# A change to a kernel

A Trainium2 kernel in Tile. Each change is traced through the code before it is run; then its result is given, and at the end why.

## The reference

~~~python
import jax, jax.numpy as jnp
from jax import lax
import numpy as np
D_MODEL = 1024
BATCH = 1
SEQ = 1024
DEPTH = 1
DEC_BATCH = 1
DEC_SEQ = 256
PAST_LEN = 128
N_MIXERS = 2
CONV_WIDTH = 3
MLSTM_HEADS = 8
QK_DIM = D_MODEL // (2 * MLSTM_HEADS)
V_DIM = D_MODEL // MLSTM_HEADS
QK_W = MLSTM_HEADS * QK_DIM
MLSTM_PROJ = 2 * QK_W + 2 * D_MODEL + 4 * MLSTM_HEADS
CHUNK = 128
D_FF = -(-8 * D_MODEL // (3 * 256)) * 256
EPS = 1e-6
kernel_name = "hybrid_conv_mlstm_bidir_encoder"
def rms_norm(x, g):
    xf = x.astype(jnp.float32)
    y = xf * lax.rsqrt(jnp.mean(xf * xf, axis=-1, keepdims=True) + EPS)
    return (y * g.astype(jnp.float32)).astype(x.dtype)
def short_conv_mixer(x, w_in, conv_w, w_out):
    S = x.shape[1]
    b, c, v = jnp.split(x @ w_in, 3, axis=-1)
    u = c * v
    pad = CONV_WIDTH // 2
    up = jnp.pad(u, ((0, 0), (pad, pad), (0, 0)))
    conv = sum(up[:, j:j + S] * conv_w[j] for j in range(CONV_WIDTH))
    return (b * conv) @ w_out
def mlstm_chunkwise(q, k, v, log_i, log_f):
    Bn, H, S, dk = q.shape
    dv = v.shape[-1]
    nc = S // CHUNK
    def to_chunks(a):
        return jnp.moveaxis(a.reshape((Bn, H, nc, CHUNK) + a.shape[3:]), 2, 0)
    xs = tuple(map(to_chunks, (q, k, v, log_i, log_f)))
    lower = jnp.tril(jnp.ones((CHUNK, CHUNK), dtype=bool))
    def step(carry, xs_c):
        C, n, m = carry
        qb, kb, vb, ib, fb = xs_c
        bcum = jnp.cumsum(fb, axis=-1)
        dmat = bcum[..., :, None] - bcum[..., None, :] + ib[..., None, :]
        dmat = jnp.where(lower, dmat, -jnp.inf)
        m_inter = bcum + m[..., None]
        m_t = jnp.maximum(m_inter, jnp.max(dmat, axis=-1))
        w_intra = jnp.exp(dmat - m_t[..., None])
        w_inter = jnp.exp(m_inter - m_t)
        scores = jnp.einsum('bhtd,bhsd->bhts', qb, kb) * w_intra
        num = (jnp.einsum('bhts,bhsv->bhtv', scores, vb)
               + w_inter[..., None] * jnp.einsum('bhtd,bhdv->bhtv', qb, C))
        den = jnp.sum(scores, axis=-1) + w_inter * jnp.einsum('bhtd,bhd->bht', qb, n)
        h = num / jnp.maximum(jnp.abs(den), jnp.exp(-m_t))[..., None]
        b_last = bcum[..., -1]
        d_last = b_last[..., None] - bcum + ib
        m_new = jnp.maximum(b_last + m, jnp.max(d_last, axis=-1))
        w_s = jnp.exp(d_last - m_new[..., None])
        decay = jnp.exp(b_last + m - m_new)
        C_new = decay[..., None, None] * C + jnp.einsum('bhs,bhsd,bhsv->bhdv', w_s, kb, vb)
        n_new = decay[..., None] * n + jnp.einsum('bhs,bhsd->bhd', w_s, kb)
        return (C_new, n_new, m_new), h
    init = (jnp.zeros((Bn, H, dk, dv), jnp.float32),
            jnp.zeros((Bn, H, dk), jnp.float32),
            jnp.zeros((Bn, H), jnp.float32))
    _, hs = lax.scan(step, init, xs)
    return jnp.moveaxis(hs, 0, 2).reshape(Bn, H, S, dv)
def mlstm_mixer(x, w_in, b_gate, norm_g, w_out):
    Bn, S, _ = x.shape
    H = MLSTM_HEADS
    proj = x @ w_in
    q, k, v, o, gates = jnp.split(
        proj, [QK_W, 2 * QK_W, 2 * QK_W + D_MODEL, 2 * QK_W + 2 * D_MODEL], axis=-1)
    def heads(a, d):
        return a.reshape(Bn, S, H, d).transpose(0, 2, 1, 3).astype(jnp.float32)
    qh = heads(q, QK_DIM) * (QK_DIM ** -0.5)
    kh = heads(k, QK_DIM)
    vh = heads(v, V_DIM)
    g = (gates.astype(jnp.float32) + b_gate.astype(jnp.float32)).transpose(0, 2, 1)
    i_f, f_f, i_b, f_b = jnp.split(g, 4, axis=1)
    h_fwd = mlstm_chunkwise(qh, kh, vh, i_f, jax.nn.log_sigmoid(f_f))
    flip = lambda a: jnp.flip(a, axis=2)
    h_bwd = flip(mlstm_chunkwise(flip(qh), flip(kh), flip(vh), flip(i_b),
                                 flip(jax.nn.log_sigmoid(f_b))))
    h = h_fwd + h_bwd
    h = h * lax.rsqrt(jnp.mean(h * h, axis=-1, keepdims=True) + EPS)
    h = h.transpose(0, 2, 1, 3).reshape(Bn, S, D_MODEL) * norm_g.astype(jnp.float32)
    h = (jax.nn.sigmoid(o.astype(jnp.float32)) * h).astype(x.dtype)
    return h @ w_out
def swiglu(x, w_in, w_out):
    gate, up = jnp.split(x @ w_in, 2, axis=-1)
    return (jax.nn.silu(gate) * up) @ w_out
def trunk(x, norms, conv_w_in, conv_w, conv_w_out,
          mlstm_w_in, mlstm_b_gate, mlstm_norm, mlstm_w_out, ffn_w_in, ffn_w_out):
    for i in range(DEPTH):
        j = i // N_MIXERS
        h = rms_norm(x, norms[i, 0])
        if i % N_MIXERS == 0:
            mix = short_conv_mixer(h, conv_w_in[j], conv_w[j], conv_w_out[j])
        else:
            mix = mlstm_mixer(h, mlstm_w_in[j], mlstm_b_gate[j], mlstm_norm[j], mlstm_w_out[j])
        x = x + rms_norm(mix, norms[i, 1])
        h = rms_norm(x, norms[i, 2])
        x = x + rms_norm(swiglu(h, ffn_w_in[i], ffn_w_out[i]), norms[i, 3])
    return x
def setup_inputs(seed: int = 0) -> dict:
    key = jax.random.key(seed)
    ks = jax.random.split(key, 16)
    n_conv = (DEPTH + N_MIXERS - 1) // N_MIXERS
    n_ml = DEPTH // N_MIXERS
    H = MLSTM_HEADS
    nrm = lambda k, s, scale: jax.random.normal(k, s, jnp.float32) * scale
    gb = jax.random.normal(ks[7], (n_ml, 4 * H), jnp.float32)
    gate_offset = jnp.concatenate([jnp.zeros((H,)), 3.0 * jnp.ones((H,)),
                                   jnp.zeros((H,)), 3.0 * jnp.ones((H,))]).astype(jnp.float32)
    return {
        "x_prompt": nrm(ks[0], (BATCH, SEQ, D_MODEL), 1.0),
        "x_sample": nrm(ks[1], (DEC_BATCH, DEC_SEQ, D_MODEL), 1.0),
        "norms": 1.0 + nrm(ks[2], (DEPTH, 4, D_MODEL), 0.05),
        "conv_w_in": nrm(ks[3], (n_conv, D_MODEL, 3 * D_MODEL), D_MODEL ** -0.5),
        "conv_w": nrm(ks[4], (n_conv, CONV_WIDTH, D_MODEL), CONV_WIDTH ** -0.5),
        "conv_w_out": nrm(ks[5], (n_conv, D_MODEL, D_MODEL), D_MODEL ** -0.5),
        "mlstm_w_in": nrm(ks[6], (n_ml, D_MODEL, MLSTM_PROJ), D_MODEL ** -0.5),
        "mlstm_b_gate": gate_offset + 0.3 * gb,
        "mlstm_norm": 1.0 + nrm(ks[8], (n_ml, D_MODEL), 0.05),
        "mlstm_w_out": nrm(ks[9], (n_ml, D_MODEL, D_MODEL), D_MODEL ** -0.5),
        "ffn_w_in": nrm(ks[10], (DEPTH, D_MODEL, 2 * D_FF), D_MODEL ** -0.5),
        "ffn_w_out": nrm(ks[11], (DEPTH, D_FF, D_MODEL), D_FF ** -0.5),
    }
def reference(x_prompt, x_sample, norms, conv_w_in, conv_w, conv_w_out,
              mlstm_w_in, mlstm_b_gate, mlstm_norm, mlstm_w_out, ffn_w_in, ffn_w_out):
    y_prompt = trunk(x_prompt, norms, conv_w_in, conv_w, conv_w_out,
                     mlstm_w_in, mlstm_b_gate, mlstm_norm, mlstm_w_out, ffn_w_in, ffn_w_out)
    y_sample = trunk(x_sample, norms, conv_w_in, conv_w, conv_w_out,
                     mlstm_w_in, mlstm_b_gate, mlstm_norm, mlstm_w_out, ffn_w_in, ffn_w_out)
    return (y_prompt, y_sample)
_drawn_inputs = setup_inputs
def setup_inputs(seed=0):
    import zlib
    import numpy as np
    out = dict(_drawn_inputs(seed))
    spreads = {}
    factors = {}
    for name, (base, spread) in spreads.items():
        noise = np.random.default_rng([zlib.crc32(name.encode()), seed]).standard_normal(out[name].shape)
        drawn = base * np.exp(spread * noise) if base else spread * noise
        out[name] = __import__('jax').numpy.asarray(drawn.astype(out[name].dtype))
    for name, factor in factors.items():
        out[name] = (out[name] * factor).astype(out[name].dtype)
    return out
~~~

## The kernel

This version passes the check below.

~~~python
from contextlib import ExitStack
import concourse.bass as bass
import concourse.tile as tile
from concourse import mybir
from concourse._compat import with_exitstack
from concourse.masks import make_identity
F32 = mybir.dt.float32
F32R = mybir.dt.float32r
AF = mybir.ActivationFunctionType
ALU = mybir.AluOpType
P = 128
D = 1024
KD = D // P
H = D // 2
SEQ_P, SEQ_S = 1024, 256
T = SEQ_P + SEQ_S
NT = T // P
F = 2816
KF = F // P
EPS = 1e-6
CH = [(0, 512), (512, 512), (1024, 256)]
GROUPS = [[2 * j, 2 * j + 1] for j in range(9)] + [[18, 19, 20, 21]]
@with_exitstack
def encoder_kernel(ctx: ExitStack, tc: tile.TileContext, xT, x, g0T, gB, cwT, w1, w2, w3, w4, out_p, out_s):
    nc = tc.nc
    PS = bass.MemoryType.PSUM
    const = ctx.enter_context(tc.tile_pool(name="const", bufs=1))
    tmp = ctx.enter_context(tc.tile_pool(name="tmp", bufs=3))
    raws = ctx.enter_context(tc.tile_pool(name="raws", bufs=2))
    ring = ctx.enter_context(tc.tile_pool(name="ring", bufs=3))
    big = ctx.enter_context(tc.tile_pool(name="big", bufs=1))
    ps = ctx.enter_context(tc.tile_pool(name="ps", bufs=8, space=PS))
    dram = ctx.enter_context(tc.tile_pool(name="dram", bufs=1, space=bass.MemoryType.DRAM))
    nhalf = const.tile([P, 4], F32, tag="nhalf", name="nhalf")
    nc.vector.memset(nhalf, -0.5)
    g0 = const.tile([P, KD], F32, tag="g0", name="g0")
    nc.scalar.dma_start(g0, g0T)
    warm = const.tile([P, 4], F32, tag="warm", name="warm")
    nc.scalar.activation(warm, nhalf, AF.Copy)
    cw = const.tile([P, 3, KD], F32, tag="cw", name="cw")
    ident = const.tile([P, P], F32, tag="ident", name="ident")
    make_identity(nc, ident)
    x1d = dram.tile([NT, P, D], F32, tag="x1d", name="x1d")
    def f32(ap):
        return ap.bitcast(F32)
    def split(hi, lo, src):
        nc.scalar.activation(hi, src, AF.Copy)
        nc.vector.tensor_tensor(out=lo, in0=src, in1=f32(hi), op=ALU.subtract)
    def new_ps(name):
        return ps.tile([P, 512], F32, tag="mm", name=name)
    order = []
    for d in range(KD):
        order += [("w1", s * KD + d) for s in (1, 2, 0)]
    order += [("w2", k) for k in range(KD)]
    for f in range(KF):
        order += [("w3", f), ("w3", KF + f)]
        for grp in GROUPS:
            if f == min(grp[-1] + 1, KF - 1):
                order += [("w4", k) for k in grp]
    pos = {key: i for i, key in enumerate(order)}
    srcs = {"w1": w1, "w2": w2, "w3": w3, "w4": w4}
    raw_tiles, w_tiles, home = {}, {}, {}
    state = {"raw": 0, "split": 0}
    def load_raw(i):
        kind, a = order[i]
        raw_tiles[i] = raws.tile([P, D], F32, tag="raw", name=f"raw{i}")
        nc.sync.dma_start(raw_tiles[i], srcs[kind][a])
    def ensure(i):
        i = min(i, len(order) - 1)
        while state["raw"] <= min(i + 1, len(order) - 1):
            load_raw(state["raw"])
            state["raw"] += 1
        while state["split"] <= i:
            s = state["split"]
            if order[s] in home:
                hi, lo = home[order[s]](s)
            else:
                hi = ring.tile([P, D], F32R, tag="wh", name=f"wh{s}")
                lo = ring.tile([P, D], F32R, tag="wl", name=f"wl{s}")
            split(hi, lo, raw_tiles.pop(s))
            w_tiles[s] = (hi, lo)
            state["split"] += 1
    def mm_feat(outs, wt, xs):
        hi, lo = wt
        for k in range(KD):
            sl = slice(k * P, (k + 1) * P)
            for j, (w, part) in enumerate(((hi, 0), (hi, 1), (lo, 0))):
                for o, c, n in outs:
                    nc.tensor.matmul(
                        o[:, :n], w[:, sl], xs(c, k, part),
                        start=k == 0 and j == 0, stop=k == KD - 1 and j == 2,
                    )
    def mm_tok(outs, xs, wts, wide=True):
        for k, (hi, lo) in enumerate(wts):
            for j, (part, w) in enumerate(((0, hi), (0, lo), (1, hi))):
                for h, o in enumerate(outs):
                    nc.tensor.matmul(
                        o, xs(k, part), w[:, h * H : (h + 1) * H] if wide else w,
                        start=k == 0 and j == 0, stop=k == len(wts) - 1 and j == 2,
                    )
            yield k
    def rstd(dst, sums, n):
        nc.vector.tensor_scalar(out=dst, in0=sums, scalar1=1.0 / D, scalar2=EPS, op0=ALU.mult, op1=ALU.add)
        nc.gpsimd.tensor_tensor(out=dst, in0=dst, in1=nhalf[:, :n], op=ALU.pow)
    def small(n, name):
        return tmp.tile([P, 4], F32, tag="small", name=name, bufs=8)[:, :n]
    def bigtile(c, part, dt, name):
        return big.tile([P, KD, CH[c][1]], dt, tag=f"b{part}{c}", name=name)
    z = {}
    with tc.tile_pool(name="ph1", bufs=1) as ph:
        ones = ph.tile([P, P], F32, tag="ones", name="ones")
        nc.vector.memset(ones, 1.0)
        UW = T + 4
        u = ph.tile([P, UW], F32, tag="u", name="u")
        for col in (0, SEQ_P + 1, SEQ_P + 2, UW - 1):
            nc.vector.memset(u[:, col : col + 1], 0.0)
        r1 = ph.tile([P, T], F32, tag="r1", name="r1")
        r2 = ph.tile([P, T], F32, tag="r2", name="r2")
        def u_off(t):
            return 1 + t if t < SEQ_P else 3 + t
        xts, h1 = [], []
        def load_x(c, k0, k1):
            t0, n = CH[c]
            if k0 == 0:
                xts.append(bigtile(c, "h", F32, f"xt{c}"))
            nc.sync.dma_start(xts[c][:, k0:k1], xT[k0:k1, :, t0 : t0 + n].rearrange("k p t -> p k t"))
        stage = bigtile(1, "l", F32, "stage")
        wd = w1.rearrange("(s d) p (k c) -> d k p s c", s=3, k=KD)
        for k in range(KD):
            load_x(0, k, k + 1)
            nc.sync.dma_start(stage[:, k, : 3 * P].rearrange("p (s c) -> p s c", s=3), wd[0, k])
        nc.sync.dma_start(cw, cwT)
        for i in range(3):
            w_tiles[i] = tuple(
                ring.tile([P, D], F32R, tag=f"w{part}", name=f"w{part}{i}") for part in "hl"
            )
        state["raw"] = state["split"] = 3
        def split_x(c, ks=range(KD)):
            n = CH[c][1]
            if ks[0] == 0:
                h1.append(
                    tuple(ph.tile([P, KD, n], F32R, tag=f"h{part}{c}", name=f"h{part}{c}") for part in "hl")
                )
            hh, hl = h1[c]
            for k in ks:
                s = g0[:, k : k + 1]
                nc.scalar.activation(hh[:, k], xts[c][:, k], AF.Copy, scale=s)
                nc.vector.scalar_tensor_tensor(
                    out=hl[:, k], in0=xts[c][:, k], scalar=s, in1=f32(hh[:, k]),
                    op0=ALU.mult, op1=ALU.subtract,
                )
        sums = {}
        def sumsq_x(c):
            n = CH[c][1]
            sq = bigtile(c, "l", F32, f"sq{c}")
            sums[c] = sq[:, 0]
            for k in range(KD):
                nc.scalar.activation(sq[:, k], xts[c][:, k], AF.Square)
                if k:
                    nc.vector.tensor_tensor(out=sq[:, 0], in0=sq[:, 0], in1=sq[:, k], op=ALU.add)
        dgs = {}
        def stats_a(c):
            q = CH[c][1] // P
            st = new_ps(f"st{c}")
            for i in range(q):
                nc.tensor.matmul(
                    st[:, i : i + 1], sums[c][:, i * P : (i + 1) * P], ones[:, 0:1], start=True, stop=True
                )
            r = small(q, f"rx{c}")
            rstd(r, st[:, :q], q)
            dg = tmp.tile([P, 512], F32, tag="tb", name=f"dg{c}")
            for i in range(q):
                nc.vector.tensor_scalar(
                    out=dg[:, i * P : (i + 1) * P], in0=ident, scalar1=r[:, i : i + 1], scalar2=None,
                    op0=ALU.mult,
                )
            dgs[c] = dg
        def stats_b(c):
            t0, n = CH[c]
            bc = new_ps(f"bc{c}")
            nc.tensor.matmul(bc[:, :n], ones, dgs[c][:, :n], start=True, stop=True)
            a = r1[:, t0 : t0 + n]
            nc.scalar.activation(a, bc[:, :n], AF.Copy)
            nc.scalar.activation(r2[:, t0 : t0 + n], bc[:, :n], AF.Square)
        hx = lambda c, k, part: h1[c][part][:, k, :]
        pt, tb, cs = {}, {}, {}
        def mm1(d, s, chunks):
            outs = []
            for c in chunks:
                pt[s, c] = new_ps(f"p{s}{d}_{c}")
                outs.append((pt[s, c], c, CH[c][1]))
            mm_feat(outs, w_tiles[pos["w1", s * KD + d]], hx)
        def evac_c(d, c):
            t0, n = CH[c]
            cs[c] = tmp.tile([P, 512], F32, tag="ta", name=f"cs{d}_{c}")
            nc.vector.tensor_tensor(
                out=cs[c][:, :n], in0=pt[1, c][:, :n], in1=r2[:, t0 : t0 + n], op=ALU.mult
            )
        def evac_v(d, c):
            t0, n = CH[c]
            uo = u_off(t0)
            nc.vector.tensor_tensor(
                out=u[:, uo : uo + n], in0=cs[c][:, :n], in1=pt[2, c][:, :n], op=ALU.mult
            )
        def conv(d, c):
            t0, n = CH[c]
            uo = u_off(t0) - 1
            tb[c] = tmp.tile([P, 512], F32, tag="tb", name=f"tb{d}_{c}")
            t = tb[c][:, :n]
            nc.scalar.activation(t, u[:, uo : uo + n], AF.Copy, scale=cw[:, 0, d : d + 1])
            for j in (1, 2):
                nc.vector.scalar_tensor_tensor(
                    out=t, in0=u[:, uo + j : uo + j + n], scalar=cw[:, j, d : d + 1], in1=t,
                    op0=ALU.mult, op1=ALU.add,
                )
            nc.vector.tensor_tensor(out=t, in0=t, in1=r1[:, t0 : t0 + n], op=ALU.mult)
        def evac_b(d, c):
            n = CH[c][1]
            if c not in z:
                z[c] = tuple(bigtile(c, part, F32R, f"z{part}{c}") for part in "hl")
            zt = tmp.tile([P, 512], F32, tag="ta", name=f"zt{d}_{c}")
            nc.vector.tensor_tensor(out=zt[:, :n], in0=tb[c][:, :n], in1=pt[0, c][:, :n], op=ALU.mult)
            split(z[c][0][:, d], z[c][1][:, d], zt[:, :n])
        for s in (1, 2, 0):
            pt[s, 0] = new_ps(f"p{s}0_0")
        for k in range(KD):
            split_x(0, [k])
            for i in range(3):
                hi, lo = w_tiles[i]
                sl = slice(k * P, (k + 1) * P)
                src = (1, 2, 0)[i] * P
                split(hi[:, sl], lo[:, sl], stage[:, k, src : src + P])
            for i, s in enumerate((1, 2, 0)):
                hi, lo = w_tiles[i]
                sl = slice(k * P, (k + 1) * P)
                for j, (w, part) in enumerate(((hi, 0), (hi, 1), (lo, 0))):
                    nc.tensor.matmul(
                        pt[s, 0], w[:, sl], hx(0, k, part),
                        start=k == 0 and j == 0, stop=k == KD - 1 and j == 2,
                    )
        load_x(1, 0, 4)
        load_x(1, 4, 8)
        load_x(2, 0, 8)
        split_x(1)
        sumsq_x(0)
        mm1(0, 1, [1])
        stats_a(0)
        split_x(2)
        mm1(0, 2, [1])
        stats_b(0)
        evac_c(0, 0)
        evac_v(0, 0)
        sumsq_x(1)
        mm1(0, 0, [1])
        stats_a(1)
        mm1(0, 1, [2])
        stats_b(1)
        evac_c(0, 1)
        evac_v(0, 1)
        sumsq_x(2)
        conv(0, 0)
        evac_b(0, 0)
        mm1(0, 2, [2])
        ensure(3)
        stats_a(2)
        mm1(0, 0, [2])
        stats_b(2)
        evac_c(0, 2)
        evac_v(0, 2)
        ensure(4)
        for c in (1, 2):
            conv(0, c)
            evac_b(0, c)
        for d in range(1, KD):
            for s in (1, 2, 0):
                ensure(pos["w1", s * KD + d] + 2)
                mm1(d, s, range(3))
                for c in range(3):
                    {1: evac_c, 2: evac_v, 0: evac_b}[s](d, c)
                if s == 2:
                    for c in range(3):
                        conv(d, c)
    h2 = {}
    with tc.tile_pool(name="ph2", bufs=1) as ph:
        for k in range(3, KD):
            home["w2", k] = lambda s: (
                ph.tile([P, D], F32R, tag=f"w2h{s}", name=f"w2h{s}"),
                ph.tile([P, D], F32R, tag=f"w2l{s}", name=f"w2l{s}"),
            )
        for key in (("w3", 0), ("w3", KF)):
            home[key] = lambda s: (
                ph.tile([P, D], F32R, tag=f"w3h{s}", name=f"w3h{s}"),
                ph.tile([P, D], F32R, tag=f"w3l{s}", name=f"w3l{s}"),
            )
        gb = []
        for i in (0, 1):
            gb.append(ph.tile([P, D], F32, tag=f"gb{i}", name=f"gb{i}"))
            nc.sync.dma_start(gb[i], gB[i].partition_broadcast(P))
        hts = {}
        def sumsq(parts, name):
            acc = small(2, name)
            for h, src in enumerate(parts):
                junk = tmp.tile([P, 512], F32, tag="ta", name=f"j_{name}_{h}")
                nc.scalar.activation(junk, src, AF.Square, accum_out=acc[:, h : h + 1])
            tot = small(1, name + "t")
            nc.vector.tensor_tensor(out=tot, in0=acc[:, 0:1], in1=acc[:, 1:2], op=ALU.add)
            rstd(tot, tot, 1)
            return tot
        def halves(ap):
            return [ap[:, :H], ap[:, H:]]
        def transposes(i):
            c = min(i // 4, 2)
            if c not in h2:
                h2[c] = tuple(bigtile(c, part, F32R, f"h2{part}{c}") for part in "hl")
            t0 = i * P - CH[c][0]
            for q in range(2):
                o = new_ps(f"tr{i}_{q}")
                for k in range(4):
                    nc.tensor.transpose(
                        o[:, k * P : (k + 1) * P], hts[i][:, (4 * q + k) * P : (4 * q + k + 1) * P], ident
                    )
                ov = o.rearrange("p (k t) -> p k t", k=4)
                split(
                    h2[c][0][:, 4 * q : 4 * q + 4, t0 : t0 + P],
                    h2[c][1][:, 4 * q : 4 * q + 4, t0 : t0 + P],
                    ov,
                )
        ensure(pos["w2", KD - 1])
        w2t = [w_tiles[pos["w2", k]] for k in range(KD)]
        mx = {}
        def mm2(*tiles):
            runs = []
            for i in tiles:
                mx[i] = [new_ps(f"mx{i}_{h}") for h in range(2)]
                c = min(i // 4, 2)
                t0 = i * P - CH[c][0]
                xs = lambda k, part, c=c, t0=t0: z[c][part][:, k, t0 : t0 + P]
                runs.append(mm_tok(mx[i], xs, w2t))
            for _ in zip(*runs):
                pass
        for i in range(NT):
            xt = ph.tile([P, D], F32, tag="xt", name=f"x{i}", bufs=2)
            nc.sync.dma_start(xt, x[i])
            if i == 0:
                mm2(0, 1)
            elif i > 1:
                mm2(i)
            o = mx.pop(i)
            r = sumsq(o, f"n1_{i}")
            x1 = ph.tile([P, D], F32, tag="x1", name=f"x1_{i}", bufs=2)
            for h in range(2):
                sl = slice(h * H, (h + 1) * H)
                nc.vector.scalar_tensor_tensor(
                    out=x1[:, sl], in0=o[h], scalar=r, in1=gb[0][:, sl], op0=ALU.mult, op1=ALU.mult
                )
            nc.vector.tensor_tensor(out=x1, in0=x1, in1=xt, op=ALU.add)
            nc.sync.dma_start(x1d[i], x1)
            r = sumsq(halves(x1), f"n2_{i}")
            hts[i] = ph.tile([P, D], F32, tag="ht", name=f"ht{i}", bufs=3)
            nc.vector.scalar_tensor_tensor(
                out=hts[i], in0=x1, scalar=r, in1=gb[1], op0=ALU.mult, op1=ALU.mult
            )
            if i > 1:
                transposes(i - 2)
            if i >= NT - 3:
                ensure(pos["w3", 0] + i - (NT - 3))
        xs2 = lambda c, k, part: h2[c][part][:, k, :]
        ig, iu = pos["w3", 0], pos["w3", KF]
        outs0 = {(s, c): new_ps(f"f0{s}_{c}") for s in (0, 1) for c in (0, 1)}
        mm_feat([(outs0[0, c], c, 512) for c in (0, 1)], w_tiles[ig], xs2)
        transposes(NT - 2)
        transposes(NT - 1)
        mm_feat([(outs0[1, c], c, 512) for c in (0, 1)], w_tiles[iu], xs2)
        for s in (0, 1):
            outs0[s, 2] = new_ps(f"f0{s}_2")
            mm_feat([(outs0[s, 2], 2, 256)], w_tiles[(ig, iu)[s]], xs2)
    with tc.tile_pool(name="ph3", bufs=1) as ph:
        yacc = [ph.tile([P, D], F32, tag=f"y{i}", name=f"y{i}") for i in range(NT)]
        acts = {}
        for k in range(KF - 2):
            home["w4", k] = lambda s: (
                ph.tile([P, D], F32R, tag="w4h", name=f"w4h{s}", bufs=2),
                ph.tile([P, D], F32R, tag="w4l", name=f"w4l{s}", bufs=2),
            )
        def act_evac(f, outs):
            ah = ph.tile([P, T], F32R, tag="ah", name=f"ah{f}", bufs=4)
            al = ph.tile([P, T], F32R, tag="al", name=f"al{f}", bufs=4)
            acts[f] = (ah, al)
            for c, (t0, n) in enumerate(CH):
                sl = tmp.tile([P, 512], F32, tag="ta", name=f"sl{f}_{c}")
                nc.scalar.activation(sl[:, :n], outs[0, c][:, :n], AF.Silu)
                a = tmp.tile([P, 512], F32, tag="tb", name=f"a{f}_{c}")
                nc.vector.tensor_tensor(out=a[:, :n], in0=sl[:, :n], in1=outs[1, c][:, :n], op=ALU.mult)
                split(ah[:, t0 : t0 + n], al[:, t0 : t0 + n], a[:, :n])
        def ffn_in(f):
            outs = {}
            for s in (0, 1):
                i = pos["w3", s * KF + f]
                ensure(i + 2)
                for c in range(3):
                    outs[s, c] = new_ps(f"f{f}{s}_{c}")
                mm_feat([(outs[s, c], c, CH[c][1]) for c in range(3)], w_tiles[i], xs2)
            act_evac(f, outs)
        def ffn_out(grp):
            last = grp[-1] == KF - 1
            ensure(pos["w4", grp[-1]] + 2)
            wts = [w_tiles[pos["w4", k]] for k in grp]
            if last:
                load_last()
            for i in range(NT):
                y = yacc[i]
                xs = lambda k, part: acts[grp[k]][part][:, i * P : (i + 1) * P]
                if last and i == NT - 1:
                    finish(i - 1)
                    finish_end(i, xs, wts)
                    break
                o = [new_ps(f"o{grp[0]}_{i}_{h}") for h in range(2)]
                for _ in mm_tok(o, xs, wts):
                    pass
                for h in range(2):
                    sl = slice(h * H, (h + 1) * H)
                    if grp[0] == 0:
                        nc.scalar.activation(y[:, sl], o[h], AF.Copy)
                    else:
                        nc.vector.tensor_tensor(out=y[:, sl], in0=y[:, sl], in1=o[h], op=ALU.add)
                if last and i:
                    finish(i - 1)
        tail = {}
        def load_last():
            parts = []
            for c, part in ((0, "h"), (0, "l"), (1, "h")):
                t = bigtile(c, part, F32, f"last{part}{c}").rearrange("p k t -> p (k t)")
                parts += [t[:, j * D : (j + 1) * D] for j in range(4)]
            tail["g3"] = parts[0]
            nc.sync.dma_start(parts[0], gB[2].partition_broadcast(P))
            for i in range(NT):
                tail[i] = parts[1 + i]
                nc.sync.dma_start(tail[i], x1d[i])
            tail["yg"] = parts[1 + NT]
        def out_row(i):
            return out_p[i] if i < SEQ_P // P else out_s[i - SEQ_P // P]
        def finish(i):
            y, g3, xr = yacc[i], tail["g3"], tail[i]
            r = sumsq(halves(y), f"n3_{i}")
            nc.vector.scalar_tensor_tensor(out=y, in0=y, scalar=r, in1=g3, op0=ALU.mult, op1=ALU.mult)
            nc.vector.tensor_tensor(out=y, in0=y, in1=xr, op=ALU.add)
            nc.sync.dma_start(out_row(i), y)
        def finish_end(i, xs, wts):
            y, g3, xr, yg = yacc[i], tail["g3"], tail[i], tail["yg"]
            blocks = [slice(0, H), slice(H, H + H // 2), slice(H + H // 2, D)]
            acc = small(4, "n3e")
            for b, sl in enumerate(blocks):
                o = new_ps(f"oe{b}")[:, : sl.stop - sl.start]
                for _ in mm_tok([o], xs, [[w[:, sl] for w in hl] for hl in wts], wide=False):
                    pass
                nc.vector.tensor_tensor(out=y[:, sl], in0=y[:, sl], in1=o, op=ALU.add)
                junk = tmp.tile([P, 512], F32, tag="ta", name=f"je{b}")
                nc.scalar.activation(
                    junk[:, : sl.stop - sl.start], y[:, sl], AF.Square, accum_out=acc[:, b : b + 1]
                )
                if b == 1:
                    part = small(1, "n3p")
                    nc.vector.tensor_tensor(out=part, in0=acc[:, 0:1], in1=acc[:, 1:2], op=ALU.add)
                    nc.vector.tensor_scalar(
                        out=part, in0=part, scalar1=1.0 / D, scalar2=EPS, op0=ALU.mult, op1=ALU.add
                    )
                nc.vector.tensor_tensor(out=yg[:, sl], in0=y[:, sl], in1=g3[:, sl], op=ALU.mult)
            r = small(1, "n3r")
            nc.vector.tensor_scalar(
                out=r, in0=acc[:, 2:3], scalar1=1.0 / D, scalar2=part, op0=ALU.mult, op1=ALU.add
            )
            nc.gpsimd.tensor_tensor(out=r, in0=r, in1=nhalf[:, :1], op=ALU.pow)
            for b, sl in enumerate(blocks):
                nc.vector.scalar_tensor_tensor(
                    out=y[:, sl], in0=yg[:, sl], scalar=r, in1=xr[:, sl], op0=ALU.mult, op1=ALU.add
                )
                (nc.sync if b != 1 else nc.scalar).dma_start(out_row(i)[:, sl], y[:, sl])
        act_evac(0, outs0)
        for f in range(1, KF):
            ffn_in(f)
            for grp in GROUPS:
                if f == min(grp[-1] + 1, KF - 1):
                    ffn_out(grp)
def kernel(
    x_prompt, x_sample, norms, conv_w_in, conv_w, conv_w_out,
    mlstm_w_in, mlstm_b_gate, mlstm_norm, mlstm_w_out, ffn_w_in, ffn_w_out,
):
    import numpy as np
    import concourse.bacc as bacc
    from concourse.bass_utils import run_bass_kernel_spmd
    a = np.ascontiguousarray
    def tiled(w, nm):
        return a(np.asarray(w).reshape(KD, P, nm, P).transpose(2, 1, 0, 3).reshape(nm, P, D))
    x = np.concatenate([np.asarray(x_prompt)[0], np.asarray(x_sample)[0]], axis=0)
    nr = np.asarray(norms)[0]
    ins = {
        "xT": a(x.T.reshape(KD, P, T)),
        "x": a(x.reshape(NT, P, D)),
        "g0T": a(nr[0].reshape(KD, P).T),
        "gB": a(nr[1:4]),
        "cwT": a(np.asarray(conv_w)[0].reshape(3, KD, P).transpose(2, 0, 1)),
        "w1": tiled(conv_w_in[0], 3 * KD),
        "w2": a(np.asarray(conv_w_out)[0].reshape(KD, P, D)),
        "w3": tiled(ffn_w_in[0], 2 * KF),
        "w4": a(np.asarray(ffn_w_out)[0].reshape(KF, P, D)),
    }
    outs = {"out_p": (SEQ_P // P, P, D), "out_s": (SEQ_S // P, P, D)}
    nc = bacc.Bacc("TRN2", target_bir_lowering=False, num_devices=1, dynamic_dma_scratch_size=1024)
    args = [nc.dram_tensor(k, v.shape, F32, kind="ExternalInput").ap() for k, v in ins.items()]
    args += [nc.dram_tensor(k, s, F32, kind="ExternalOutput").ap() for k, s in outs.items()]
    with tile.TileContext(nc) as tc:
        encoder_kernel(tc, *args)
    r = run_bass_kernel_spmd(nc, [ins], core_ids=[0])
    got = r.results[0]
    return (
        got["out_p"].reshape(1, SEQ_P, D),
        got["out_s"].reshape(1, SEQ_S, D),
    )
~~~

## The check

Each version is built for the chip and then run in the instruction-level simulator with its race detector on. The run must end, and the outputs must be finite and agree with the reference within bounds. A version can fail by a data race, a semaphore race, a deadlock, NaN or inf, wrong values, a read of memory that it has not written, or a refusal by the build. The simulator fills memory that was never written with NaN and refuses most reads of bytes that still belong to an earlier tile. Tile gives a tile its slot at its first write; tiles of one tag take their slots in the order in which the code first writes them, while other ready work may be reordered; a deadlock over slots is found when the kernel is built. The race detector takes semaphore waits and drains, with what follows from them, as order. Queue order serves between TensorE's matmuls and transposes, except in the row-tile case below; on another engine it does not order a compute instruction's write after an earlier compute instruction's read, whatever the distance. It also counts as data races, when nothing orders them, two engines on one PSUM bank and 32-partition quadrant, reads included; two matmuls from different row tiles of one tiling mode into one bank and quadrant; and two Pool instructions in which different Q7 cores both read or both write the same 16 partitions, the cores being counted from each operand's start partition. A wait on an engine's compute instruction covers its earlier compute instructions. Most reads of SBUF or PSUM bytes last written under another tensor's name are refused, padding included.

## Change 1, to the kernel above

~~~diff
--- before.py
+++ after.py
@@ -99,11 +99,22 @@
                         start=k == 0 and j == 0, stop=k == len(wts) - 1 and j == 2,
                     )
             yield k
-    def rstd(dst, sums, n):
-        nc.vector.tensor_scalar(out=dst, in0=sums, scalar1=1.0 / D, scalar2=EPS, op0=ALU.mult, op1=ALU.add)
+    def rstd(dst, sums, n, pin=lambda ins: ins):
+        pin(nc.vector.tensor_scalar(out=dst, in0=sums, scalar1=1.0 / D, scalar2=EPS, op0=ALU.mult, op1=ALU.add))
         nc.gpsimd.tensor_tensor(out=dst, in0=dst, in1=nhalf[:, :n], op=ALU.pow)
     def small(n, name):
         return tmp.tile([P, 4], F32, tag="small", name=name, bufs=8)[:, :n]
+    def sumsq(parts, name, pin=lambda ins: ins):
+        acc = small(2, name)
+        for h, src in enumerate(parts):
+            junk = tmp.tile([P, 512], F32, tag="ta", name=f"j_{name}_{h}")
+            nc.scalar.activation(junk, src, AF.Square, accum_out=acc[:, h : h + 1])
+        tot = small(1, name + "t")
+        pin(nc.vector.tensor_tensor(out=tot, in0=acc[:, 0:1], in1=acc[:, 1:2], op=ALU.add))
+        rstd(tot, tot, 1, pin)
+        return tot
+    def halves(ap):
+        return [ap[:, :H], ap[:, H:]]
     def bigtile(c, part, dt, name):
         return big.tile([P, KD, CH[c][1]], dt, tag=f"b{part}{c}", name=name)
     z = {}
@@ -297,17 +308,6 @@
             gb.append(ph.tile([P, D], F32, tag=f"gb{i}", name=f"gb{i}"))
             nc.sync.dma_start(gb[i], gB[i].partition_broadcast(P))
         hts = {}
-        def sumsq(parts, name):
-            acc = small(2, name)
-            for h, src in enumerate(parts):
-                junk = tmp.tile([P, 512], F32, tag="ta", name=f"j_{name}_{h}")
-                nc.scalar.activation(junk, src, AF.Square, accum_out=acc[:, h : h + 1])
-            tot = small(1, name + "t")
-            nc.vector.tensor_tensor(out=tot, in0=acc[:, 0:1], in1=acc[:, 1:2], op=ALU.add)
-            rstd(tot, tot, 1)
-            return tot
-        def halves(ap):
-            return [ap[:, :H], ap[:, H:]]
         def transposes(i):
             c = min(i // 4, 2)
             if c not in h2:
@@ -411,7 +411,6 @@
                 y = yacc[i]
                 xs = lambda k, part: acts[grp[k]][part][:, i * P : (i + 1) * P]
                 if last and i == NT - 1:
-                    finish(i - 1)
                     finish_end(i, xs, wts)
                     break
                 o = [new_ps(f"o{grp[0]}_{i}_{h}") for h in range(2)]
@@ -422,9 +421,13 @@
                     if grp[0] == 0:
                         nc.scalar.activation(y[:, sl], o[h], AF.Copy)
                     else:
-                        nc.vector.tensor_tensor(out=y[:, sl], in0=y[:, sl], in1=o[h], op=ALU.add)
-                if last and i:
-                    finish(i - 1)
+                        add = nc.vector.tensor_tensor(out=y[:, sl], in0=y[:, sl], in1=o[h], op=ALU.add)
+                        if last:
+                            pin(add)
+                if last:
+                    if i:
+                        finish(i - 1)
+                    stats(i)
         tail = {}
         def load_last():
             parts = []
@@ -439,42 +442,67 @@
             tail["yg"] = parts[1 + NT]
         def out_row(i):
             return out_p[i] if i < SEQ_P // P else out_s[i - SEQ_P // P]
+        pin = tc.keep_in_program_order
+        def stats(i):
+            tail["r", i] = sumsq(halves(yacc[i]), f"n3_{i}", pin)
+        def scale_y(i, sl):
+            y = yacc[i][:, sl]
+            pin(
+                nc.vector.scalar_tensor_tensor(
+                    out=y, in0=y, scalar=tail["r", i], in1=tail["g3"][:, sl], op0=ALU.mult, op1=ALU.mult
+                )
+            )
+        def add_x(engine, i, sl):
+            y = yacc[i][:, sl]
+            pin(engine.tensor_tensor(out=y, in0=y, in1=tail[i][:, sl], op=ALU.add))
+            nc.sync.dma_start(out_row(i)[:, sl], y)
         def finish(i):
-            y, g3, xr = yacc[i], tail["g3"], tail[i]
-            r = sumsq(halves(y), f"n3_{i}")
-            nc.vector.scalar_tensor_tensor(out=y, in0=y, scalar=r, in1=g3, op0=ALU.mult, op1=ALU.mult)
-            nc.vector.tensor_tensor(out=y, in0=y, in1=xr, op=ALU.add)
-            nc.sync.dma_start(out_row(i), y)
+            every = slice(0, D)
+            scale_y(i, every)
+            add_x(nc.vector, i, every)
         def finish_end(i, xs, wts):
             y, g3, xr, yg = yacc[i], tail["g3"], tail[i], tail["yg"]
             blocks = [slice(0, H), slice(H, H + H // 2), slice(H + H // 2, D)]
             acc = small(4, "n3e")
+            finish(i - 2)
+            stats(i - 1)
             for b, sl in enumerate(blocks):
-                o = new_ps(f"oe{b}")[:, : sl.stop - sl.start]
+                n = sl.stop - sl.start
+                o = new_ps(f"oe{b}")[:, :n]
                 for _ in mm_tok([o], xs, [[w[:, sl] for w in hl] for hl in wts], wide=False):
                     pass
-                nc.vector.tensor_tensor(out=y[:, sl], in0=y[:, sl], in1=o, op=ALU.add)
+                pin(nc.vector.tensor_tensor(out=y[:, sl], in0=y[:, sl], in1=o, op=ALU.add))
                 junk = tmp.tile([P, 512], F32, tag="ta", name=f"je{b}")
-                nc.scalar.activation(
-                    junk[:, : sl.stop - sl.start], y[:, sl], AF.Square, accum_out=acc[:, b : b + 1]
-                )
+                nc.scalar.activation(junk[:, :n], y[:, sl], AF.Square, accum_out=acc[:, b : b + 1])
+                pin(nc.vector.tensor_tensor(out=yg[:, sl], in0=y[:, sl], in1=g3[:, sl], op=ALU.mult))
                 if b == 1:
                     part = small(1, "n3p")
-                    nc.vector.tensor_tensor(out=part, in0=acc[:, 0:1], in1=acc[:, 1:2], op=ALU.add)
-                    nc.vector.tensor_scalar(
-                        out=part, in0=part, scalar1=1.0 / D, scalar2=EPS, op0=ALU.mult, op1=ALU.add
+                    pin(nc.vector.tensor_tensor(out=part, in0=acc[:, 0:1], in1=acc[:, 1:2], op=ALU.add))
+                    pin(
+                        nc.vector.tensor_scalar(
+                            out=part, in0=part, scalar1=1.0 / D, scalar2=EPS, op0=ALU.mult, op1=ALU.add
+                        )
                     )
-                nc.vector.tensor_tensor(out=yg[:, sl], in0=y[:, sl], in1=g3[:, sl], op=ALU.mult)
+            lo, hi = slice(0, H), slice(H, D)
+            scale_y(i - 1, lo)
             r = small(1, "n3r")
-            nc.vector.tensor_scalar(
-                out=r, in0=acc[:, 2:3], scalar1=1.0 / D, scalar2=part, op0=ALU.mult, op1=ALU.add
-            )
-            nc.gpsimd.tensor_tensor(out=r, in0=r, in1=nhalf[:, :1], op=ALU.pow)
+            pin(
+                nc.vector.tensor_scalar(
+                    out=r, in0=acc[:, 2:3], scalar1=1.0 / D, scalar2=part, op0=ALU.mult, op1=ALU.add
+                )
+            )
+            pin(nc.gpsimd.tensor_tensor(out=r, in0=r, in1=nhalf[:, :1], op=ALU.pow))
+            scale_y(i - 1, hi)
+            add_x(nc.gpsimd, i - 1, lo)
             for b, sl in enumerate(blocks):
-                nc.vector.scalar_tensor_tensor(
-                    out=y[:, sl], in0=yg[:, sl], scalar=r, in1=xr[:, sl], op0=ALU.mult, op1=ALU.add
-                )
-                (nc.sync if b != 1 else nc.scalar).dma_start(out_row(i)[:, sl], y[:, sl])
+                pin(
+                    nc.vector.scalar_tensor_tensor(
+                        out=y[:, sl], in0=yg[:, sl], scalar=r, in1=xr[:, sl], op0=ALU.mult, op1=ALU.add
+                    )
+                )
+                nc.scalar.dma_start(out_row(i)[:, sl], y[:, sl])
+                if b == 0:
+                    add_x(nc.vector, i - 1, hi)
         act_evac(0, outs0)
         for f in range(1, KF):
             ffn_in(f)
~~~

### Trace

1. The diff, hunk by hunk.
- Hunk 1: `rstd` gains a `pin` argument; `sumsq` and `halves` move to kernel scope, and `sumsq` gains `pin`. Touches tags "small" (bufs=8) and "ta" (bufs=3).
- Hunk 2: removes the old `sumsq` and `halves` from phase 2.
- Hunk 3: removes `finish(i - 1)` before `finish_end` at i = NT - 1.
- Hunk 4: pins the PSUM-evacuating adds of the last group; for the last group calls `finish(i - 1)` when i > 0, then `stats(i)`. Touches `yacc`, `tail["r", i]`.
- Hunk 5: `pin = tc.keep_in_program_order`; new `stats`, `scale_y`, `add_x`; `finish` uses them; `finish_end` begins with `finish(i - 2)` and `stats(i - 1)`, handles tile i-1 in two halves, one add on GpSimd, and issues tile i's output DMAs from `nc.scalar`. In `finish_end` it touches `yacc[7..9]`, `tail[7..9]`, `out_p[7]`, `out_s[0..1]`.

2. The moved helpers. `sumsq` uses `small`, `tmp`, `rstd`, all defined above it at kernel scope. Phase 2 calls `sumsq(o, ...)` with the default identity `pin`, so its instructions are unchanged. `rstd(r, st[:, :q], q)` in phase 1 is likewise unchanged. Closed.

3. The name `pin` in `ffn_out`. It is bound in `encoder_kernel` scope by `pin = tc.keep_in_program_order`, ahead of `act_evac(0, outs0)`, and `ffn_out` is first called after that. The lambdas' parameter named `pin` is local to `rstd` and `sumsq`. The definition of `keep_in_program_order` is not printed, and the Trainium skill does not say what it does; nothing below rests on it.

4. The last-group loop by hand. NT = 1280/128 = 10. The last group is [18, 19, 20, 21], since grp[-1] = 21 = KF - 1.
- i = 0: adds into y0, then `stats(0)`.
- i = 1: adds into y1, `finish(0)`, `stats(1)`.
- i = 5: adds into y5, `finish(4)`, `stats(5)`.
- i = 8: adds into y8, `finish(7)`, `stats(8)`.
- i = 9: `finish_end(9, xs, wts)` and `break`.
So on entry to `finish_end`, tiles 0 to 7 are finished and stored, and `tail["r", 8]` exists.

5. The head of `finish_end` with i = 9. `finish(i - 2)` is `finish(7)`. Has tile 7 been finished already? Step 4 shows that the trip i = 8 ran `if last: if i: finish(i - 1)`, which is `finish(7)`. Both `scale_y` and `add_x` work in place: `out=y, in0=y` on `yacc[7]`. With y the accumulated FFN output, the first call leaves y1 = y·r·g3 + x1. The second call uses the same `tail["r", 7]` and leaves y2 = y1·r·g3 + x1. Then `nc.sync.dma_start(out_row(7)[:, sl], y)` sends y2 to `out_p[7]`, tokens 896 to 1023 of the prompt output. y2 equals y1 only if (y·r·g3 + x1)·r·g3 = y·r·g3, which random data does not meet. The values are finite and wrong at order one for 128 rows, provided the second DMA lands last.

6. Ordering around the second `finish(7)`. The second `scale_y` writes `yacc[7]`, which the first output DMA reads. That is a write after read on a pool tile, and Tile tracks such dependencies and emits the wait on that DMA's completion. The second DMA reads `yacc[7]` after the second `add_x`, so it waits on that add, which follows the second `scale_y`, which waited for the first DMA to complete. The Trainium skill, "DMA: Bandwidth & Descriptors", states that a shared queue does not order two DMAs and that only the completion semaphore does; here the chain passes through that semaphore. The two writes of `out_p[7]` are therefore ordered, there is no race, and y2 is what remains.

7. The second `stats(8)`. `stats(i - 1)` recomputes the sum of squares of `yacc[8]`, which has not been scaled yet, and replaces `tail["r", 8]` with an equal value. The first `tot` for tile 8 is left with no reader beyond its own `rstd`. This is redundant work and does no harm to tile 8.

8. Tile 8 in halves. `scale_y(8, lo)`, `scale_y(8, hi)`, `add_x(nc.gpsimd, 8, lo)`, and at b = 0 `add_x(nc.vector, 8, hi)`: each half is scaled once, added once and stored once into `out_s[0]`. The GpSimd operands `yacc[8][:, :512]` and `tail[8][:, :512]` are SBUF, fp32, all 128 partitions from partition 0, so the operand is legal. Its Pool neighbour is the `pow` on `r` and `nhalf`, also from partition 0, so each Q7 core keeps its own 16 partitions in both. `tail[8]` is written by the DMA in `load_last` under the same tile name before these reads.

9. Tile 9. The three blocks 0:512, 512:768, 768:1024 are added, squared into `acc[:, b]`, and multiplied into `yg` as before; only the position of the `yg` product moves. `oe0..2` are read by VectorE alone. Each output DMA on `nc.scalar` reads a block after the VectorE write, ordered by Tile. `out_s[1]` is covered once.

10. Slots of "small", eight of them. Each `stats` takes two tiles. Numbering from `stats(7)`: acc7 = 0, tot7 = 1, acc8 = 2, tot8 = 3, `n3e` = 4, acc8' = 5, tot8' = 6, `n3p` = 7, `n3r` = 8. tot7 now lives until the second `finish(7)`, which the code places before tiles 5 to 8 are written. `n3e` is declared before acc8' but first written after it, in block 0; slots are given at first write, so the order is acc8', tot8', `n3e`, `n3p`, `n3r`. At `n3r` the live tiles are tot8', `n3e`, `n3p` and `n3r`, four of eight. No cycle appears.

11. Slots of "ta" and "mm". Each `junk` is written once by ScalarE and released. `stats(8)` adds two more such writes with three slots, and none is held across a wait. The PSUM tiles `o` are freed by their adds, which in program order come before `finish` and `stats` of the same trip; a VectorE chain in program order follows the data flow, since every producer is traced before its consumer. No pool grows, so space is unchanged.

12. Weighing. The certain fault is step 5: tile 7 is normalised and given its residual twice, on every schedule, and step 6 shows the second store overwrites the first in order. All bytes read were written, and the values stay finite. A refusal or deadlock through the unprinted `keep_in_program_order` is not supported by any printed line. The forecast is wrong values in `out_p[7]`.

Verdict before the run: it gives wrong values (chance of passing: 2 in 100).

### Result

The version gave wrong values.

~~~text
output 0 (1, 1024, 1024): relative error 5.071e-01 (under 2e-2 is asked for); farthest at (0, 999, 735): 18.158924102783203 for 6.135974407196045
output 1 (1, 256, 1024): relative error 8.723e-07 (under 2e-2 is asked for); farthest at (0, 65, 738): -1.7659621238708496 for -1.7659695148468018
~~~

## Trying a fix

Step 5 found this fault: row 999 of output 0, where 18.158924102783203 stands for 6.135974407196045, lies in tile 7, while output 1 agrees at 8.723e-07. The repair must leave one `finish(7)`, the loop's; the repeated `stats(8)` of step 7 goes with it.

~~~diff
--- before.py
+++ after.py
@@ -465,6 +465,4 @@
             blocks = [slice(0, H), slice(H, H + H // 2), slice(H + H // 2, D)]
             acc = small(4, "n3e")
-            finish(i - 2)
-            stats(i - 1)
             for b, sl in enumerate(blocks):
                 n = sl.stop - sl.start
~~~

The trip i = 8 still runs `finish(7)` and `stats(8)`, so tile 7 is scaled and stored once, and `tail["r", 8]` exists before `scale_y(i - 1, lo)` reads it. Two fewer "small" tiles and two fewer "ta" tiles are written, so no slot total grows. The remaining risk is a different schedule around the pinned instructions and the GpSimd add, which the failed run passed without a race. A pass is expected. Chance of passing: 95 in 100.

The patched version passed the check.

The run confirms that one `finish(7)` gives values within bounds, with no race, refusal or deadlock over slots; the patched version was not run on a chip. The patch cures the fault and adds no order. "The repair must leave one `finish(7)`, the loop's" is too strong: by the code, skipping that call at i = 8 and keeping the two deleted lines would also do. Deleting `stats(i - 1)` was not tested alone, and it gives up only a recomputation.

## Why change 1 failed

The deciding rule comes from the code: an in-place scale and residual add (`out=y, in0=y` in `scale_y` and `add_x`) may run once per tile. Before the change, the loop finished tiles 0 to 7 and the single `finish(i - 1)` ahead of `finish_end` finished tile 8. A chip would be harmed too: the duplicate arithmetic is in the program on every schedule.

The trace in hindsight. The forecast was right. Steps 4 and 5 decided it, by running the last-group loop by hand into `finish_end`. Step 3 holds two slips that do not touch the verdict. `pin` is a parameter of `rstd` and `sumsq`, while the lambdas' own parameter is `ins`. Its claim that nothing below rests on `keep_in_program_order` is too strong, since step 11 argues from a VectorE chain in program order, which assumes what the name suggests. The runs settle that the build accepts the call, with no refusal or deadlock. They also bear out step 6, as no race was reported, and steps 8 and 9, as output 1 was within bounds in the failing run. The trace named no second fault, and none showed. The redundant `stats(8)` of step 7 is absent from the patched version.

To carry over. When an in-place epilogue such as a scale and residual add is moved between a lagged loop body and a special last-trip function, list the tile indices each call site covers and check that every tile is finished exactly once.
